# A change to a kernel

A Trainium2 kernel in raw Bass. Each change is traced through the code before it is run; then its result is given, and at the end why.

## The inputs

From the reference program:

~~~python
D_MODEL = 1024
BATCH = 1
SEQ = 256
DEPTH = 1
CTX_LEN = 256
GRID_W = 64
A_HEADS = 4
A_DK = 128
A_DV = 128
A_KW = A_HEADS * A_DK
A_VW = A_HEADS * A_DV
A_CHUNK = 64
B_GROUPS = 4
B_GW = 128
B_W = B_GROUPS * B_GW
B_CHUNK = 2 * GRID_W
D_FF = -(-8 * D_MODEL // (3 * 256)) * 256
N_MOD = 6
EPS = 1e-6
CTX_STATE_COLS = 2 * A_KW + A_VW
SPLIT_IDX = (A_KW, 2 * A_KW, 2 * A_KW + A_VW, 3 * A_KW + A_VW, 3 * A_KW + 2 * A_VW,
             3 * A_KW + 2 * A_VW + B_W, 3 * A_KW + 2 * A_VW + 2 * B_W,
             3 * A_KW + 2 * A_VW + 2 * B_W + D_MODEL)
IN_COLS = 3 * A_KW + 2 * A_VW + 2 * B_W + 2 * D_MODEL
DEPTH_2 = 2
N_MIXERS = 2
N_SB_LAYERS = (DEPTH_2 + 1) // 2
N_MLA_LAYERS = DEPTH_2 // 2
Q_BLOCK = 128
SB_HEADS = 16
SB_HEAD_DIM = D_MODEL // SB_HEADS
MLA_HEADS = 16
MLA_Q_LORA = 256
MLA_KV_LORA = 128
MLA_NOPE_DIM = 64
MLA_ROPE_DIM = 32
MLA_V_DIM = 64
ROPE_THETA = 10000.0
D_FF_2 = 2816
FFN_RESIDUAL_WEIGHT = 0.5
N_NORMS_PER_LAYER = 6
def setup_inputs(seed=0):
    out = dict(first_inputs(seed))
    for name, value in second_inputs(seed + 1).items():
        if name != "x":
            out[name + "_2"] = value
    return out
def setup_inputs(seed=0):
    import zlib
    import numpy as np
    out = dict(_drawn_inputs(seed))
    spreads = {}
    factors = {'ctx': 4.762,
     'c_ctx': 6.229,
     'b_mod': 3.159,
     'g_norm_a': 2.827,
     'ln_v_g': 5.714,
     'ln_v_b': 36.357,
     'b_s': 3.184,
     'mla_q_norm_2': 3.235}
    for name, (base, spread) in spreads.items():
        noise = np.random.default_rng([zlib.crc32(name.encode()), seed]).standard_normal(out[name].shape)
        drawn = base * np.exp(spread * noise) if base else spread * noise
        out[name] = __import__('jax').numpy.asarray(drawn.astype(out[name].dtype))
    for name, factor in factors.items():
        out[name] = (out[name] * factor).astype(out[name].dtype)
    return out
~~~

## The kernel

This version passes the check below. Parts that the changes do not touch are left out, as marked.

~~~python
from contextlib import ExitStack
import concourse.bass as bass
from concourse import mybir
F32 = mybir.dt.float32
F32R = mybir.dt.float32r
I32 = mybir.dt.int32
ALU = mybir.AluOpType
ACT = mybir.ActivationFunctionType
AX = mybir.AxisListType.X
P = 128
T = 256
D = 1024
KD = D // P
FT = 22
# ... lines 15 to 18 left out
UP = 44
FFN = {0: 0, 1: 1, 3: 2, 4: 3, 6: 4}
# ... lines 21 to 50 left out
class Values:
    def __init__(self):
        self.value, self.count, self.sems, self.known = {}, {}, {}, False
    def sig(self, kind, *of):
        n = self.count[kind] = self.count.get(kind, 0) + 1
        assert self.value.setdefault((kind, *of), n) == n, (kind, of)
        return (self.sems.get(kind), 1)
    def at(self, kind, *of):
        return (self.sems[kind], self.value[kind, *of]) if self.known else (None, 0)
# ... lines 60 to 63 left out
class Ring:
# ... lines 65 to 69 left out
    def take(self, name, free):
        n = len(self.tiles)
        while self.i % n in self.held:
            self.i += 1
        z, self.i = self.i % n, self.i + 1
        before = self.free.get(z)
        self.place[name], self.free[z] = z, free
        return self.tiles[z], before
# ... lines 78 to 81 left out
    def of(self, name):
        return self.tiles[self.place.get(name, 0)]
# ... lines 84 to 89 left out
class Port:
    def __init__(self, eng):
        self.eng, self.met = eng, {}
    def wait_ge(self, sem, value):
        if sem is not None and self.met.get(sem.num, 0) < value:
            self.met[sem.num] = value
            self.eng.wait_ge(sem, value)
def build(nc, a, out):
    plan = weight_plan()
    chunk = {(kind, i): j for j, (kind, i, _) in enumerate(plan)}
    ctx = ExitStack()
    with ctx:
# ... lines 102 to 114 left out
        MOD = fixed("MOD", 96, shape=[P, 48, 2])
        VEC = fixed("VEC", 64)
        LBV = fixed("LBV", 48)
        STA = at_("STA", [P, 16, 8], silc_at)
        RP = fixed("RP", 16, shape=[P, 8, 2])
# ... lines 120 to 142 left out
        BANK = Ring([ctx.enter_context(nc.psum_tensor(f"PS{i}", [P, 512], F32)) for i in range(8)])
# ... lines 144 to 154 left out
        FIRST = tuple(range(KD))
# ... lines 156 to 160 left out
        HH = ph("HH", 0, [P, KD, T], F32R)
        HL = ph("HL", 8, [P, KD, T], F32R)
        HCH = ph("HCH", 16, [P, KD, T], F32R)
        HCL = ph("HCL", 24, [P, KD, T], F32R)
# ... lines 165 to 196 left out
        AH = ph("AH", 80, [P, 8, T], F32R)
        AL = ph("AL", 88, [P, 8, T], F32R)
# ... lines 199 to 208 left out
        TN = Ring([ph(f"TN{i}", 72 + 2 * i, [P, 512]) for i in range(2)])
# ... lines 210 to 243 left out
        PT = Ring([ph(f"PT{i}", 88 + 2 * i, [P, 512]) for i in range(3)])
# ... lines 245 to 250 left out
        MSC = 1.0 / 96 ** 0.5
# ... lines 252 to 258 left out
        def four(t):
            return t.rearrange("p (a b) -> p a b", a=4)
# ... lines 261 to 264 left out
        def bc(v, n=64):
            return v.unsqueeze(2).to_broadcast([P, v.shape[1], n])
        def G2(layer, i, k, n):
            c = S_NG2 + (layer * 6 + i) * 8 + k
            return SM[:, c:c + n]
        V = Values()
        sig, at = V.sig, V.at
# ... lines 272 to 279 left out
        BEFORE = {1: (0, 0), 2: (0, 2), 3: (0, 4), 4: (1, 0), 5: (1, 2), 6: (1, 4)}
# ... lines 281 to 284 left out
        def after(name):
            return at(*name) if name else (None, 0)
        def bank(name, free):
            tile, before = BANK.take(name, free)
            return tile, after(before)
# ... lines 290 to 295 left out
        def pe_program(pe, e):
# ... lines 297 to 313 left out
            def gate_step(src, k, *tiles):
                xh, xl, low = ((HH, HL, "hl"), (HCH, HCL, "hcl"))[src]
# ... lines 316 to 318 left out
                for i in tiles:
# ... lines 320 to 324 left out
                    for t in range(2):
                        o_ = b[:, t * T:(t + 1) * T]
# ... lines 327 to 427 left out
            def gla_scores(dr):
                b, empty = bank(("gs", dr), ("gsc", dr))
# ... lines 430 to 439 left out
                for z in range(2):
                    b, empty = bank(("kt", dr, z), ("ktc", dr, z))
# ... lines 442 to 447 left out
            def gla_states(dr):
                b3 = []
                for z in range(3):
                    b, empty = bank(("gst", dr, z), ("ss", dr, 2, 3))
# ... lines 452 to 462 left out
            def gla_out(dr):
                b2 = []
                for z in range(2):
                    b, empty = bank(("go", dr, z), ("o", dr, z))
# ... lines 467 to 471 left out
                for t in range(2):
                    for h in range(4):
                        hs = slice(h * P, (h + 1) * P)
# ... lines 475 to 485 left out
            for z in range(4):
                b, empty = bank(("kc", z), ("kcc", z))
# ... lines 488 to 493 left out
            for dr in range(2):
                b, empty = bank(("s0", dr), ("s0c", dr))
# ... lines 496 to 527 left out
            for z in range(2):
                b, empty = bank(("ob", z), ("om", z))
# ... lines 530 to 539 left out
            for g in range(4):
                b, empty = bank(("sg", g), ("sgd", g))
# ... lines 542 to 555 left out
            for which, (kind, low) in enumerate((("wpa", "al"), ("wpb", "bl"))):
                xh, xl = AH[:, 4 * which:4 * which + 4, :], AL[:, 4 * which:4 * which + 4, :]
                for c in range(2):
                    for t2 in range(2):
                        name = ("mg", which, c, t2)
                        b, empty = bank(name, ("mgd", "a" if which == 0 else "b", c, t2))
                        pe.wait_ge(*at("dve", low))
                        pe.wait_ge(*empty)
                        for t in range(2):
                            for k in range(4):
                                w, wl, split = weights(kind, 2 * c + k // 2)
                                pe.wait_ge(*split)
                                s = slice(k % 2 * 512 + (2 * t2 + t) * P, k % 2 * 512 + (2 * t2 + t) * P + P)
                                m = three(b[:, t * T:(t + 1) * T], w[:, s], wl[:, s], xh[:, k, :], xl[:, k, :], k == 0,
                                          k == 3)
# ... lines 571 to 577 stand in the diff
                for y in range(4):
                    m = e.transpose(o_[:, y * P:(y + 1) * P], src[:, (4 * z + y) * P:(4 * z + y + 1) * P], IDN)
                m.then_inc(*sig("xt", b, h, z))
            def turn_gated(v, j, h):
                o_, empty = bank(("gt", v, j, h), ("gl", v, j, h))
                gg = GG.of(("gg", v, j, h))
                pe.wait_ge(*at("gg", v, j, h))
                pe.wait_ge(*empty)
                for y in range(2):
                    m = e.transpose(o_[:, y * P:(y + 1) * P], gg[:, y * P:(y + 1) * P], IDN)
# ... lines 588 to 590 left out
            def wide(name, kind, i, h, free, lh, ll, first, last):
                w, wl, split = weights(kind, i)
                pe.wait_ge(*split)
                if first:
                    for n in range(2):
                        o_, empty = bank((*name, h, n), free(n))
# ... lines 597 to 603 left out
            def narrow(name, kind, i, h, free, first, last, between=None, n=512):
                w, wl, split = weights(kind, i)
                pe.wait_ge(*split)
                if first:
                    o_, empty = bank(name, free)
                    pe.wait_ge(*empty)
                o_ = BANK.of(name)
                for y in range(2):
                    k = 2 * (i % 4) + y
                    l, ll = XH[:, k, h * P:(h + 1) * P], XL[:, k, h * P:(h + 1) * P]
                    s = slice(y * n, (y + 1) * n)
                    e.matmul(o_[:, 0:n], l, w[:, s], start=(k == 0), stop=False, skip_group_check=True)
                    e.matmul(o_[:, 0:n], l, wl[:, s], start=False, stop=False, skip_group_check=True)
                    m = e.matmul(o_[:, 0:n], ll, w[:, s], start=False, stop=(k == KD - 1), skip_group_check=True)
# ... lines 618 to 636 left out
            def out_step(name, kind, xh, xl, low, free):
                def step(p, h):
                    pe.wait_ge(*low(p, h))
                    m = wide((name,), kind, p, h, lambda n: free(h, n), xh[:, p, h * P:(h + 1) * P],
                             xl[:, p, h * P:(h + 1) * P], p == 0, p == KD - 1)
# ... lines 642 to 645 left out
            def ffn(v):
                def step(p, h):
# ... lines 648 to 651 left out
                    if p < UP:
                        j, c = p // 4, p % 4
                        pe.wait_ge(*at("xl", v, h, min(c, 2)))
                        m = narrow(("up", v, j, h), "up", UP * FFN[v] + p, h, ("gg", v, j, h), c == 0, c == 3, between)
                        if h or c == 3:
                            m.then_inc(*sig("up", v, p, h))
                        used[chunk["up", UP * FFN[v] + p]] = ("up", v, p, 1)
# ... lines 659 to 673 left out
            def sv_step(p, h):
                n, c = p // 4, p % 4
                pe.wait_ge(*at("xl", 2, h, min(c, 2)))
# ... lines 677 to 680 left out
            def rows_spread(b):
                o_, empty = bank(("rk", b), ("rkc", b))
                pe.wait_ge(*at("rr", b, 1, "x"))
                pe.wait_ge(*empty)
                turned_rows(o_, RP[:, b, :], 0, 2).then_inc(*sig("rk", b))
            def first_heads():
                rows_spread(2)
                pair("sbqk", 0, ("sqk", 0), ("qk", 0, 1), XH, XL, at("xl", 2, 1, 2))
            lagged(KD, sv_step, 2, None, first_heads)
            def sb_back(h):
                p0 = 64 * (h % 2)
                if h % 2 == 0:
                    b, empty = bank(("sbo", h // 2), ("ol", 2, h // 2))
# ... lines 694 to 711 left out
            def sb_scores(h):
                p0, qk = 64 * (h % 2), QK.of(("qk", h // 2))
                b, empty = bank(("sbs", h), ("aw", h))
# ... lines 715 to 721 left out
            for pr in range(10):
                if 1 <= pr < 8:
                    pair("sbqk", pr, ("sqk", pr), ("qk", pr, 1), XH, XL, at("xl", 2, 1, 2))
# ... lines 725 to 746 left out
            o_, empty = bank(("ktab",), ("act", "ktab"))
# ... lines 748 to 752 left out
            def mla_step(p, h):
                pe.wait_ge(*at("xl", 5, h, min(p, 2)))
# ... lines 755 to 758 left out
            def latents_turned(h):
                o_, empty = bank(("ct", h), ("kr", h))
# ... lines 761 to 765 left out
            def keys(h, z):
                w, wl, split = weights("mlakv", 0)
                o_, empty = bank(("kk", h, z), ("kf", h, z, 1))
# ... lines 769 to 777 left out
            def values(h):
# ... lines 779 to 782 left out
                for n in range(2):
                    o_, empty = bank(("vl", h, n), ("dve" if n else "act", "vl", h))
# ... lines 785 to 789 left out
            def queries(x):
                o_, empty = bank(("mq", x), ("qf", x))
# ... lines 792 to 801 left out
            def scores(h, i):
                o_, empty = bank(("ms", h, i), ("ex", h, i, 1 if h else 3))
# ... lines 804 to 818 left out
            def weights_turned(h, i):
                o_, empty = bank(("mt", h, i), ("pt", h, i))
# ... lines 821 to 826 left out
            def mixed(h, i):
                g = i // 2 if h else i
                if h == 0 or i % 2 == 0:
                    o_, empty = bank(("mo", h, g), ("ot", h, g))
                    pe.wait_ge(*empty)
                o_, pt = BANK.of(("mo", h, g)), PT.of(("pt", h, i))
# ... lines 833 to 843 left out
            def mixed_turned(h, z):
                o_, empty = bank(("ott", h, z), ("ol", 5, h, z))
# ... lines 846 to 921 left out
        def act_program(ac, e):
            cursor = [0]
            def split(last):
                while cursor[0] <= min(last, len(plan) - 1):
                    j = cursor[0]
                    if plan[j][0] == "mod":
                        cursor[0] += 1
                        continue
                    s, c = slot[j], plan[j][2]
                    ac.wait_ge(s_raw[s], 16 * (j // SLOTS + 1))
                    e.activation(WH[s][:, 0:c], RAW[s][:, 0:c], ACT.Copy).then_inc(*sig("hi", j))
                    cursor[0] += 1
            def split_to(kind, i):
                split(chunk[kind, i if kind == "mod" else 2 * i + 1] + 5)
            def rows_in(n):
                e.dma_start(GROW[n % 2][:, :], a["grow"][n:n + 1, :].to_broadcast([P, D])).then_inc(s_grow[n % 2], 16)
            def roots(nm, src, ready):
# ... lines 939 to 943 left out
                e.activation(RS[nm], SSQ[nm], ACT.Sqrt, bias=EPSV, scale=1.0 / D).then_inc(*sig("act", "rs", nm))
# ... lines 945 to 947 left out
            def halves(k):
                ac.wait_ge(*at("dve", "hn", k))
                e.activation(HH[:, k, :], XF[:, k, :], ACT.Identity, bias=MOD[:, k, 0:1], scale=1.0).then_inc(*sig("hh", k))
            def context_halves(k):
                ac.wait_ge(*at("dve", "hcn", k))
                e.activation(HCH[:, k, :], XC[:, k, :], ACT.Identity, bias=MOD[:, k, 1:2],
                             scale=1.0).then_inc(*sig("hch", k))
            def mod_rows(i):
                mr, before = MR.take(("mr", i), ("modt", i))
                ac.wait_ge(*at("modp", i))
                ac.wait_ge(*after(before))
# ... lines 959 to 984 left out
            rows_in(0)
# ... lines 986 to 1035 left out
            def gla_exps(dr):
# ... lines 1037 to 1042 left out
                e.activation(E0[:, :, :], DD[:, :, :], ACT.Exp, scale=s).then_inc(*sig("ge", dr, 0))
                e.activation(E1[:, :, :], DD[:, :, :], ACT.Exp, scale=-s).then_inc(*sig("ge", dr, 1))
# ... lines 1045 to 1050 left out
            def gla_scores(dr):
# ... lines 1052 to 1054 left out
                e.activation(SC[:, :, :], four(BANK.of(("gs", dr))[:, :]), ACT.Copy).then_inc(*sig("gsc", dr))
# ... lines 1056 to 1062 left out
            for z in range(4):
                ac.wait_ge(*at("kc", z))
                e.activation(Kc[:, 2 * z:2 * z + 2, :], two(BANK.of(("kc", z))[:, :]),
                             ACT.Copy, scale=-1.0).then_inc(*sig("kcc", z))
# ... lines 1067 to 1083 left out
            rows_in(1)
# ... lines 1085 to 1096 left out
            e.activation(ST[:, 16:18], ST[:, 13:17:2], ACT.Sqrt, bias=EPSV, scale=1.0).then_inc(*sig("act", "ln rs"))
            ac.wait_ge(*at("dve", "on"))
            e.activation(ST[:, 24:32], ST[:, 40:48], ACT.Sqrt, bias=EPSV, scale=1.0 / P).then_inc(*sig("act", "on rs"))
# ... lines 1100 to 1132 left out
            def square_of(b, h, n):
                sta = STA[:, 2 * b + h, :]
                if b < 2 and n:
                    ac.wait_ge(*at("xa", b, h, 0))
                    e.activation(JUNK[:, :], X[:, h, :], ACT.Square, accum_out=sta[:, 0:1]).then_inc(*sig("sq", b, h, 1))
                elif b >= 2:
                    banks, end = block_end(b, h)
                    ac.wait_ge(*(at("y", b, h, 1) if n else end))
                    e.activation(JUNK[:, n * 512:(n + 1) * 512], BANK.of(banks[n])[:, :], ACT.Square,
                                 accum_out=sta[:, n:n + 1]).then_inc(*sig("sq", b, h, n))
            def root(b, h):
                sta = STA[:, 2 * b + h, :]
                ac.wait_ge(*(at("sq", b, h, 1) if b < 2 else at("rr", b, h, "sum")))
                s = sta[:, 0:1] if b < 2 else sta[:, 2:3]
# ... lines 1147 to 1155 stand in the diff
            def scale_of_input(b, h):
                sta = STA[:, 2 * b + h, :]
                ac.wait_ge(*at("x", b, h, 1))
# ... lines 1159 to 1164 stand in the diff
                square_of(b, 0, 0)
                if b == 6:
                    between()
                square_of(b, 0, 1)
                root(b, 0)
                if b == 6:
                    split(c0 + 2)
                    turned(b, 0, 0)
                    turned(b, 0, 1)
                    split(c0 + 4)
                elif b < 7:
                    split(c0 + 4)
                    turned(b, 0, 0)
                    if b > 1:
                        turned(b, 0, 1)
                square_of(b, 1, 0)
                if b < 2:
                    turned(b, 0, 1)
                square_of(b, 1, 1)
# ... lines 1184 to 1199 stand in the diff
                sl, before = SL.take(("sl", v, j, h), ("gg", v, j, h))
                ac.wait_ge(*at("up", v, 4 * j + 3, h))
                ac.wait_ge(*after(before))
                g = BANK.of(("up", v, j, h))[:, 0:T]
                if v:
                    ac.wait_ge(*at("rr", v, h, "x"))
                    m = e.activation(sl[:, :], g, ACT.Silu, scale=RP[:, v, h:h + 1])
                else:
# ... lines 1208 to 1213 left out
            def ffn(v):
                e.preload_act_table_set("silu_and_others")
                c0 = chunk["up", UP * FFN[v]]
                for p in range(UP + FT):
# ... lines 1218 to 1222 left out
                    split(c0 + p + AHEAD)
# ... lines 1224 to 1231 left out
            def angles():
                ac.wait_ge(*at("dve", "ang", 7))
                e.activation(SIN[:, :], ANG[:, :], ACT.Sin).then_inc(*sig("act", "sin"))
                e.activation(NN[:, :], ANG[:, :], ACT.Abs).then_inc(*sig("act", "abs"))
                ac.wait_ge(*at("act", "abs"))
                e.activation(COS[:, :], NN[:, :], ACT.Sin, bias=PIV, scale=-1.0).then_inc(*sig("act", "cos"))
                e.activation(IDNR[:, :], IDN, ACT.Copy)
                e.activation(NEGR[:, :], NEGM, ACT.Copy).then_inc(*sig("act", "mask"))
# ... lines 1240 to 1246 stand in the diff
            boundary(2, chunk["sbv", 0])
            def values_kept(n, h):
                ac.wait_ge(*at("sv", 4 * n + 3, h))
                ac.wait_ge(*at("rr", 2, h, "x"))
                e.activation(VT[:, h, n * 512:(n + 1) * 512], BANK.of(("sv", n, h))[:, :], ACT.Copy,
                             scale=RP[:, 2, h:h + 1]).then_inc(*sig("svc", n, h))
            def rows_kept_of(b, dst):
                ac.wait_ge(*at("rk", b))
# ... lines 1255 to 1269 left out
            for pr in range(10):
                if 1 <= pr <= 8:
                    hs = (2 * pr - 2, 2 * pr - 1)
                    for h in hs:
                        ab, before = AB.take(("ab", h), ("ln", h))
                        ac.wait_ge(*at("sbs", h))
                        ac.wait_ge(*after(before))
                        e.activation(ab[:, :], BANK.of(("sbs", h))[:, 0:384], ACT.Abs).then_inc(*sig("ab", h, 0))
                    for h in hs:
                        ab = AB.of(("ab", h))
                        ac.wait_ge(*at("ab", h, 0))
                        e.activation(ab[:, :], ab[:, :], ACT.Exp, scale=-1.0).then_inc(*sig("ab", h, 1))
                    for h in hs:
                        ln, before = LNB.take(("ln", h), ("sp_", h))
                        ac.wait_ge(*at("ab", h, 1))
                        ac.wait_ge(*after(before))
                        e.activation(ln[:, :], AB.of(("ab", h))[:, :], ACT.Ln, bias=ONE[:, 0:1]).then_inc(*sig("ln", h))
                ahead = chunk["sbqk", 0] + min(2 * pr + max(5, min(pr + 2, 9)), 26)
                split(ahead - 2)
                if 1 <= pr <= 8:
                    for h in hs:
                        hi, before = SPH.take(("sp", h), ("sbm", h))
                        ac.wait_ge(*at("spm", h, 1))
                        ac.wait_ge(*after(before))
# ... lines 1294 to 1297 left out
                if 1 <= pr <= 8:
                    for h in hs:
                        aw, before = AW.take(("aw", h), ("sbo", h))
                        ac.wait_ge(*at("sbm", h))
                        ac.wait_ge(*after(before))
                        e.activation(aw[:, :], BANK.of(("sbs", h))[:, 0:384], ACT.Exp).then_inc(*sig("aw", h))
            e.preload_act_table_set("sqrt_and_others")
            boundary(3, chunk["up", UP * FFN[3]])
            e.dma_start(POS[:, :], a["pos"].to_broadcast([P, T])).then_inc(s_pos, 16)
            ffn(3)
            boundary(4, chunk["up", UP * FFN[4]])
            ffn(4)
            def latents(h):
                b, nrm = BANK.of(("mp", h)), NRM[:, h, :]
                ac.wait_ge(*at("mp", 3, h))
                ac.wait_ge(*at("lat", h, "scale"))
                e.activation(JUNK[:, 0:256], b[:, 0:256], ACT.Square, scale=nrm[:, 0:1], accum_out=nrm[:, 2:3])
                e.activation(JUNK[:, 256:384], b[:, 256:384], ACT.Square, scale=nrm[:, 1:2],
                             accum_out=nrm[:, 3:4]).then_inc(*sig("lsq", h))
                ac.wait_ge(*at("lsq", h))
                e.activation(nrm[:, 4:6], nrm[:, 2:4], ACT.Sqrt, bias=EPSV, scale=1.0).then_inc(*sig("lrq", h))
            def latents_turned(h):
                hs = slice(h * P, (h + 1) * P)
                ac.wait_ge(*at("cg", h))
                e.activation(KR[:, hs], BANK.of(("ct", h))[:, 384:512], ACT.Copy, scale=MSC).then_inc(*sig("kr", h))
                e.activation(CH[:, :, hs], TN.of(("cg", h))[:, 0:384].rearrange("p (a b) -> p a b", a=3),
                             ACT.Copy).then_inc(*sig("ch", h))
            def keys_kept(h, z):
                hs = slice(h * P, (h + 1) * P)
                ac.wait_ge(*at("kk", h, z))
                for y in range(2):
                    r = NOPE[y]
                    e.activation(KF[r, 8 * z + y:8 * z + 8:2, hs], four(BANK.of(("kk", h, z))[r, :]), ACT.Copy,
                                 scale=MSC).then_inc(*sig("kf", h, z, y))
# ... lines 1332 to 1343 left out
            def weighed(h, i):
                px, before = PX.take(("px", h, i), ("mt", h, i))
                b, mx = BANK.of(("ms", h, i)), MX.of(("mx", h, i))
                ac.wait_ge(*at("mx", h, i))
                ac.wait_ge(*after(before))
                n = T if h else P
                for y in range(2 if h else 4):
                    s = slice(y * n, (y + 1) * n)
                    e.activation(px[:, s], b[:, s], ACT.Exp, bias=mx[:, y:y + 1],
                                 scale=1.0).then_inc(*sig("ex", h, i, y))
            def weights_turned(h, i):
                pt, before = PT.take(("pt", h, i), ("mo", h, i))
                ac.wait_ge(*at("mt", h, i))
                ac.wait_ge(*after(before))
                e.activation(pt[:, :], BANK.of(("mt", h, i))[:, :], ACT.Copy).then_inc(*sig("pt", h, i))
            def mixed_turned(h, z):
                ac.wait_ge(*at("ott", h, z))
                e.activation(MOH[:, 4 * z:4 * z + 4, h * P:(h + 1) * P], four(BANK.of(("ott", h, z))[:, :]),
# ... lines 1362 to 1369 left out
            boundary(5, chunk["mla", 0], first_latents)
# ... lines 1371 to 1415 left out
            split(chunk["up", UP * FFN[6] + 1])
# ... lines 1417 to 1419 left out
        def dve_program(dv, e):
            cursor = [0]
            def split(last):
                while cursor[0] <= min(last, len(plan) - 1):
                    j = cursor[0]
                    if plan[j][0] == "mod":
                        cursor[0] += 1
                        continue
                    s, c = slot[j], plan[j][2]
                    dv.wait_ge(*at("hi", j))
                    e.tensor_tensor(WL[s][:, 0:c], RAW[s][:, 0:c], WH[s][:, 0:c].bitcast(F32),
                                    ALU.subtract).then_inc(*sig("lo", j))
                    cursor[0] += 1
# ... lines 1433 to 1438 left out
            def mod_added(i):
                dv.wait_ge(*at("modt", i))
                b = BANK.of(("modt", i))
                if i // 4 in (2, 5):
                    n, c = i // 4 // 3, slice(i % 4 * T, i % 4 * T + T)
                    dv.wait_ge(s_grow[n], 16)
                    e.tensor_tensor(GROW[n][:, c], b[:, 0:T], GROW[n][:, c], ALU.add).then_inc(*sig("mod", i))
                else:
                    c0, step = (i, KD) if i in FIRST else (2 * i, 1)
                    e.tensor_tensor(MOD[:, c0:c0 + step + 1:step, :], two(b[:, 0:4]),
                                    SM[:, S_BMOD + c0:S_BMOD + c0 + step + 1:step].unsqueeze(2).to_broadcast([P, 2, 2]),
                                    ALU.add).then_inc(*sig("mod", i))
# ... lines 1451 to 1453 left out
            def mod_rows(i):
# ... lines 1455 to 1457 left out
                dv.wait_ge(*after(before))
# ... lines 1459 to 1464 left out
            def scale_of(name, dst, gcol, mcol, which, n):
                e.tensor_scalar(VEC[:, dst:dst + n], MOD[:, mcol:mcol + n, which], 1.0, None,
                                ALU.add).then_inc(*sig("dve", name, dst, "+"))
# ... lines 1468 to 1505 left out
            e.tensor_tensor(L(0), L(1), L(2), ALU.add).then_inc(*sig("dve", "lb", 2))
# ... lines 1507 to 1511 left out
            e.tensor_scalar(L(5), L(4), -1.0, 1.0, ALU.mult, ALU.add).then_inc(*sig("dve", "lb", 5))
# ... lines 1513 to 1533 left out
            for src, dst in enumerate((FX, FC)):
                for c in range(4):
                    dv.wait_ge(*at("fs", src, c))
                    for t in range(2):
                        i = 2 * c + t
                        e.tensor_scalar(dst[:, i, :], dst[:, i, :], OMLB(i), LB(i), ALU.mult,
                                        ALU.add).then_inc(*sig("fm", src, i))
# ... lines 1541 to 1544 left out
            for i in range(8):
                e.tensor_tensor_scan(Pc[:, i, :], ONE[:, 0:1].to_broadcast([P, T]), Lc[:, i, :], 0.0, ALU.mult,
                                     ALU.add).then_inc(*sig("dve", "pcs", i))
            split_to("win", 6)
            for i in range(4):
                dv.wait_ge(*at("dve", "pcs", i))
                e.tensor_scalar(Pc[:, i, :], Pc[:, i, :], -1.0, Pc[:, i, T - 1:T], ALU.mult,
                                ALU.add).then_inc(*sig("dve", "pcr", i))
# ... lines 1553 to 1567 left out
            def gla_sums(dr):
                F = FX[:, 4 * dr:4 * dr + 4, :]
                dv.wait_ge(*at("lg", dr))
                e.tensor_scalar(F, F, -1.0, 1.0, ALU.mult, ALU.add).then_inc(*sig("dve", "k1", dr))
# ... lines 1572 to 1574 left out
                for h in range(4):
                    e.tensor_tensor_scan(PF[:, h, :], RM[:, :], LG[:, h, :], 0.0, ALU.mult,
                                         ALU.add).then_inc(*sig("pf", dr, h))
# ... lines 1578 to 1583 left out
                e.tensor_tensor(c16(DD), c16(LG if dr else PF), bc(HV), ALU.subtract).then_inc(*sig("dd", dr, 0))
# ... lines 1585 to 1607 left out
            def gla_states(dr):
# ... lines 1609 to 1614 left out
                for z, n in enumerate([0, 1, 2] if dr == 0 else [3, 2, 1]):
                    for h in range(4):
# ... lines 1617 to 1620 left out
                        e.scalar_tensor_tensor(SS[:, 3 * h + z, :], prev, AV[:, 4 * h + n:4 * h + n + 1], b[:, c:c + P],
                                               ALU.mult, ALU.add).then_inc(*sig("ss", dr, z, h))
            def gla_out(dr):
                dv.wait_ge(*at("go", dr))
                for t in range(2):
# ... lines 1626 to 1628 left out
                    else:
                        dv.wait_ge(*at("o", 0, t))
                        e.tensor_tensor(O[:, t, :], O[:, t, :], b[:, :], ALU.add).then_inc(*sig("o", 1, t))
            split_to("win", 8)
            gla_sums(0)
            for dr in range(2):
                dv.wait_ge(*at("s0", dr))
                e.tensor_copy(S0[:, 4 * dr:4 * dr + 4, :], four(BANK.of(("s0", dr))[:, :])).then_inc(*sig("s0c", dr))
# ... lines 1637 to 1669 left out
            e.tensor_reduce(ST[:, 40:48], eight(OSQ), AX, ALU.add).then_inc(*sig("dve", "on"))
# ... lines 1671 to 1674 left out
            for t in range(2):
# ... lines 1676 to 1680 left out
                e.tensor_tensor(GV[:, t, :], GV[:, t, :], ROW[:, 1, :], ALU.add).then_inc(*sig("dve", "lnv", t, 2))
# ... lines 1682 to 1684 left out
            e.tensor_tensor(eight(O), eight(O), bc(ST[:, 32:40], P), ALU.mult).then_inc(*sig("dve", "on o"))
# ... lines 1686 to 1704 left out
            for g in range(4):
                ta, before = TA.take(("sgd", g), ("sgm", g))
                dv.wait_ge(*at("sg", g))
                dv.wait_ge(*after(before))
                e.tensor_tensor(two(ta[:, :]), two(BANK.of(("sg", g))[:, 0:T]),
                                ROW[:, 2, g * P:(g + 1) * P].unsqueeze(1).to_broadcast([P, 2, P]),
                                ALU.add).then_inc(*sig("sgd", g))
# ... lines 1712 to 1731 left out
            def merged(c, t2):
# ... lines 1733 to 1738 left out
                e.tensor_tensor(MG[:, mt:mt + 2, :], MG[:, mt:mt + 2, :], GB[:, mt:mt + 2, :],
                                ALU.add).then_inc(*sig("mgd", "s", c, t2))
# ... lines 1741 to 1757 left out
            scale_of("vf", 40, S_GFFN, 32, 0, 8)
            def updates(b, h):
                (banks, end), (grow, come) = block_end(b, h), rows_of(b)
                dv.wait_ge(*end)
                dv.wait_ge(*come)
                if b < 2:
                    dv.wait_ge(*at("mod", 12 * b + 11))
                for n in (1, 0):
                    y, before = Y.take(("y", b, h, n), ("xa" if b < 2 else "x", b, h, n))
                    dv.wait_ge(*after(before))
                    if b >= 2 and n == 0:
                        dv.wait_ge(*at("sq", b, h, 0))
                    e.tensor_tensor(y[:, :], BANK.of(banks[n])[:, :], grow[:, n * 512:(n + 1) * 512],
                                    ALU.mult).then_inc(*sig("y", b, h, n))
            def added(b, h):
                if b < 2:
                    dv.wait_ge(s_x, 16)
                    for n in (1, 0):
                        x = X[:, h, n * 512:(n + 1) * 512]
                        dv.wait_ge(*at("y", b, h, n))
                        e.tensor_tensor(x, x, Y.of(("y", b, h, n))[:, :], ALU.add).then_inc(*sig("xa", b, h, n))
            def sum_of(b, h):
                sta = STA[:, 2 * b + h, :]
                if b >= 2:
                    dv.wait_ge(*at("sq", b, h, 1))
                    e.tensor_tensor(sta[:, 2:3], sta[:, 0:1], sta[:, 1:2], ALU.add).then_inc(*sig("rr", b, h, "sum"))
            def inverse(b, h):
                dv.wait_ge(*at("rq", b, h))
                e.reciprocal(STA[:, 2 * b + h, 4:5], STA[:, 2 * b + h, 3:4]).then_inc(*sig("rr", b, h))
            def renewed(b, h, n):
                c = slice(n * 512, (n + 1) * 512)
                x, r = X[:, h, c], STA[:, 2 * b + h, 4:5]
                dv.wait_ge(*at("rr", b, h))
                if b == 0:
                    if n == 0:
                        XN.take(("x", h), None)
                    m = e.tensor_scalar(XN.of(("x", h))[:, c], x, r, None, ALU.mult)
                elif b == 1:
                    dv.wait_ge(s_grow[0], 32)
                    m = e.scalar_tensor_tensor(x, x, r, GROW[0][:, c], ALU.mult, ALU.mult)
                else:
# ... lines 1799 to 1819 stand in the diff
                dv.wait_ge(*at("xh", b, h, q))
                e.tensor_tensor(XL[:, s[0], s[1]], four(TN.of(("tn", b, h, q // 2))[:, :])[:, o % 4:o % 4 + n, :],
                                XH[:, s[0], s[1]].bitcast(F32), ALU.subtract).then_inc(*sig("xl", b, h, q))
            def turned(b, h, z):
                for q in (2,) if z else (0, 1):
                    low_halves(b, h, q)
            def scale_of_input(b, h):
                dv.wait_ge(*at("rq", b, h, "x"))
                e.reciprocal(RP[:, b, h:h + 1], STA[:, 2 * b + h, 6:7]).then_inc(*sig("rr", b, h, "x"))
            def scale_of_latents(h):
                dv.wait_ge(*at("rr", 5, h, "x"))
# ... lines 1831 to 1836 stand in the diff
                    between()
                added(b, 0)
                if b < 2:
                    split(c0 + 3)
                sum_of(b, 0)
                inverse(b, 0)
                renewed(b, 0, 0)
                renewed(b, 0, 1)
                if b == 6:
                    split(c0 + 2)
                    scaled(b, 0, 0)
                    turned(b, 0, 0)
                    scaled(b, 0, 1)
                    turned(b, 0, 1)
                    split(c0 + 3)
                elif 1 < b < 6:
                    split(c0 + 3)
                    scaled(b, 0, 0)
                    scaled(b, 0, 1)
                    turned(b, 0, 0)
                elif b < 2:
                    split(c0 + 3)
                    scaled(b, 0, 0)
                    turned(b, 0, 0)
                    scaled(b, 0, 1)
                updates(b, 1)
                if b < 6:
                    turned(b, 0, 1)
                added(b, 1)
                sum_of(b, 1)
                if b < 7:
                    split(c0 + 4)
                inverse(b, 1)
                renewed(b, 1, 0)
                renewed(b, 1, 1)
                if b < 7:
                    if b < 2:
                        scaled(b, 1, 0)
                        split(c0 + 5)
                        turned(b, 1, 0)
                        if b:
                            scale_of_input(b, 0)
                        scaled(b, 1, 1)
                        turned(b, 1, 1)
                    else:
                        split(c0 + 5)
                        scale_of_input(b, 0)
                        if b == 5:
                            scale_of_latents(0)
                        scaled(b, 1, 0)
                        scaled(b, 1, 1)
                        turned(b, 1, 0)
                        turned(b, 1, 1)
                    if b == 5:
                        between()
                    split(c0 + 6)
                    if b:
                        scale_of_input(b, 1)
            def gate(v, j, h):
                gg, before = GG.take(("gg", v, j, h), ("gt", v, j, h))
                dv.wait_ge(*at("sl", v, j, h))
                dv.wait_ge(*after(before))
                u, sl = BANK.of(("up", v, j, h))[:, T:2 * T], SL.of(("sl", v, j, h))
# ... lines 1900 to 1904 left out
            def gated(v, j, h):
                hs = slice(h * P, (h + 1) * P)
# ... lines 1907 to 1909 left out
            def ffn(v):
                c0 = chunk["up", UP * FFN[v]]
                for p in range(UP + FT):
# ... lines 1913 to 1921 left out
                    split(c0 + p + AHEAD)
                    if p == UP + 7 and v == 3:
                        angles()
            def angles():
# ... lines 1926 to 1930 left out
                e.tensor_scalar(NN[:, :], ANG[:, :], 0.15915494309189535, 12582912.0, ALU.mult,
                                ALU.add).then_inc(*sig("dve", "ang", 2))
                dv.wait_ge(*at("dve", "ang", 2))
                e.tensor_scalar(NM[:, :], NN[:, :], 12582912.0, None, ALU.subtract).then_inc(*sig("dve", "ang", 3))
                for z, c in enumerate((6.28125, 0.0019340515136718750, 1.2556659146e-06)):
                    dv.wait_ge(*at("dve", "ang", 3 + z))
                    e.scalar_tensor_tensor(ANG[:, :], NM[:, :], -c, ANG[:, :], ALU.mult,
                                           ALU.add).then_inc(*sig("dve", "ang", 4 + z))
                dv.wait_ge(*at("dve", "ang", 6))
                e.tensor_scalar(ANG[:, :], ANG[:, :], 3.1415925, -3.1415925, ALU.min, ALU.max).then_inc(*sig("dve", "ang", 7))
                dv.wait_ge(*at("act", "sin"))
                dv.wait_ge(*at("act", "mask"))
                for z, p0 in enumerate((64, 0)):
                    r = slice(p0 + 32, p0 + 64)
                    e.memset(TAB[64 - p0:128 - p0, z, :], 1.0)
                    e.tensor_copy(TAB[p0:p0 + 32, z, :], COS[p0:p0 + 32, :])
                    m = e.tensor_scalar(TAB[r, z, :], SIN[r, :], CST[r, C_SGN:C_SGN + 1], None, ALU.mult)
# ... lines 1948 to 1954 stand in the diff
            boundary(2, chunk["sbv", 0])
            dv.wait_ge(*at("dn", 1, FT - 1, 1))
            e.tensor_scalar(NU[:, 0, :], TRI, -1.0, None, ALU.mult)
            e.tensor_scalar(NU[:, 1, :], ONE, -1.0, None, ALU.mult).then_inc(*sig("dve", "nu"))
            for p in range(KD):
                split(chunk["sbv", 0] + p + AHEAD)
            split(chunk["sbqk", 0] + 4)
            def heads_out(pr):
# ... lines 1963 to 1965 left out
            for pr in range(10):
                if 1 <= pr <= 8:
                    for h in (2 * pr - 2, 2 * pr - 1):
                        sp, before = SPB.take(("sp_", h), ("spl", h))
                        dv.wait_ge(*at("ln", h))
                        dv.wait_ge(*after(before))
                        e.scalar_tensor_tensor(sp[:, :], BANK.of(("sbs", h))[:, 0:384], 0.0, LNB.of(("ln", h))[:, :],
                                               ALU.max, ALU.add).then_inc(*sig("sp_", h))
                    for h in (2 * pr - 2, 2 * pr - 1):
                        lo, before = SPL.take(("sp", h), ("sbm", h))
                        dv.wait_ge(*at("sph", h))
                        dv.wait_ge(*after(before))
                        e.tensor_tensor(lo[:, :], SPB.of(("sp_", h))[:, :], SPH.of(("sp", h))[:, :].bitcast(F32),
                                        ALU.subtract).then_inc(*sig("spl", h))
                if pr < 8:
                    qk, before = QK.take(("qk", pr), ("sbs", 2 * pr + 1))
# ... lines 1982 to 1984 left out
                    dv.wait_ge(*after(before))
# ... lines 1986 to 1991 left out
            boundary(3, chunk["up", UP * FFN[3]])
            ffn(3)
            boundary(4, chunk["up", UP * FFN[4]])
            ffn(4)
            def latents(h):
                b, nrm, rp = BANK.of(("mp", h)), NRM[:, h, :], RP[:, 5, h:h + 1]
                dv.wait_ge(*at("lrq", h))
                e.reciprocal(nrm[:, 6:8], nrm[:, 4:6]).then_inc(*sig("lat", h, "inverse"))
# ... lines 2000 to 2002 left out
                dv.wait_ge(*at("lat", h, "inverse"))
# ... lines 2004 to 2008 left out
                e.tensor_tensor(four(CN[:, h, 384:512]), KRT[:, h, 0:32].unsqueeze(1).to_broadcast([P, 4, 32]),
                                KRT[:, h, 32:64].unsqueeze(1).to_broadcast([P, 4, 32]),
                                ALU.add).then_inc(*sig("cn", h, 3))
            def latents_gained(h):
                cg, before = TN.take(("cg", h), ("cl", h))
                dv.wait_ge(*at("ct", h))
                dv.wait_ge(*after(before))
                e.tensor_tensor(cg[:, 0:384].rearrange("p (a b) -> p a b", a=3),
                                BANK.of(("ct", h))[:, 0:384].rearrange("p (a b) -> p a b", a=3),
                                bc(SM[:, S_QN:S_QN + 3], P), ALU.mult).then_inc(*sig("cg", h))
            def latents_low(h):
                hs = slice(h * P, (h + 1) * P)
                dv.wait_ge(*at("ch", h))
                e.tensor_tensor(CL[:, :, hs], TN.of(("cg", h))[:, 0:384].rearrange("p (a b) -> p a b", a=3),
# ... lines 2023 to 2032 left out
            def greatest(h, i):
                mx, before = MX.take(("mx", h, i), ("ex", h, i, 1 if h else 3))
                dv.wait_ge(*at("ms", h, i))
                dv.wait_ge(*after(before))
                v = (two if h else four)(BANK.of(("ms", h, i))[:, :])
                e.tensor_reduce(mx[:, 0:2 if h else 4], v, AX, ALU.max, negate=True).then_inc(*sig("mx", h, i))
            def mixed(h, g):
                rd, before = RD.take(("rd", h, g), ("ot", h, g))
                v = BANK.of(("mo", h, g))[:, 0:260].rearrange("p (a b) -> p a b", b=65)
                dv.wait_ge(*at("mo", h, 2 * g + 1 if h else g))
                dv.wait_ge(*after(before))
                e.reciprocal(rd[:, :], v[:, :, 64]).then_inc(*sig("rd", h, g))
                dv.wait_ge(*at("rd", h, g))
                e.tensor_tensor(four(OT[:, h, g * T:(g + 1) * T]), v[:, :, 0:64], bc(rd[:, :], 64),
                                ALU.mult).then_inc(*sig("ot", h, g))
            def mixed_turned(h, z):
                s = (slice(4 * z, 4 * z + 4), slice(h * P, (h + 1) * P))
                dv.wait_ge(*at("oh", 5, h, z))
                e.tensor_tensor(MOL[:, s[0], s[1]], four(BANK.of(("ott", h, z))[:, :]), MOH[:, s[0], s[1]].bitcast(F32),
# ... lines 2052 to 2054 left out
            boundary(5, chunk["mla", 0], lambda: latents(0))
# ... lines 2056 to 2100 left out
            split(chunk["up", UP * FFN[6] + 1])
            boundary(6, chunk["up", UP * FFN[6]], lambda: mixed_turned(1, 1))
            ffn(6)
            boundary(7, None)
# ... lines 2105 to 2123 left out
        def sp_program(sp, e):
# ... lines 2125 to 2139 left out
            e.dma_start(X[:, :, :], a["xt"]).then_inc(s_x, 16)
# ... lines 2141 to 2162 left out
        for program, engine in zip(programs, (nc.tensor, nc.scalar, nc.vector, nc.gpsimd, nc.sync)):
            program(Port(engine), engine)
def kernel(**inputs):
# ... lines 2166 to 2214 left out
    up = [g["w_up"][0]] + list(g["ffn_w_in_2"].reshape(4, D, 2 * FT * P))
# ... lines 2216 to 2257 left out
~~~

## The check

Each version is built for the chip and then run in the instruction-level simulator with its race detector on. The run must end, and the outputs must be finite and agree with the reference within bounds. A version can fail by a data race, a semaphore race, a deadlock, NaN or inf, wrong values, a read of memory that it has not written, or a refusal by the build. The simulator fills memory that was never written with NaN and refuses most reads of bytes that still belong to an earlier tile. The race detector takes semaphore waits and drains, with what follows from them, as order. Queue order serves between TensorE's matmuls and transposes, except in the row-tile case below; on another engine it does not order a compute instruction's write after an earlier compute instruction's read, whatever the distance. It also counts as data races, when nothing orders them, two engines on one PSUM bank and 32-partition quadrant, reads included; two matmuls from different row tiles of one tiling mode into one bank and quadrant; and two Pool instructions in which different Q7 cores both read or both write the same 16 partitions, the cores being counted from each operand's start partition. A wait on an engine's compute instruction covers its earlier compute instructions. Most reads of SBUF or PSUM bytes last written under another tensor's name are refused, padding included.

## Change 1, to the kernel above

~~~diff
--- before.py
+++ after.py
@@ -571,7 +571,7 @@
                         m.then_inc(*sig(*name))
                     used[chunk[kind, 2 * c]] = used[chunk[kind, 2 * c + 1]] = name
             def turn(b, h, z):
-                o_, empty = bank(("xt", b, h, z), ("tn", b, h, z))
+                o_, empty = bank(("xt", b, h, z), ("tn", b, h, z) if b else ("tn1", h) if z else ("tn", 0, h, 1))
                 src = XN.of(("x", h)) if b == 0 else X[:, h, :]
                 pe.wait_ge(*at("x", b, h, z))
                 pe.wait_ge(*empty)
@@ -1147,9 +1147,23 @@
                 half = b in HALVED
                 e.activation(sta[:, 3:4], s, ACT.Sqrt, bias=EPS4 if half else EPSV,
                              scale=(4.0 if half else 1.0) / D).then_inc(*sig("rq", b, h))
+            def scaled(h):
+                tn, o_ = TN.of(("tn", 0, h, 1)), BANK.of(("xt", 0, h, 1))
+                ac.wait_ge(*at("xt", 0, h, 1))
+                if h:
+                    ac.wait_ge(*at("xl", 0, 0, 2))
+                ac.wait_ge(*at("dve", "vf", 40))
+                for y in range(4):
+                    c = slice(y * P, (y + 1) * P)
+                    m = e.activation(tn[:, c], o_[:, c], ACT.Identity, scale=VEC[:, 44 + y:45 + y],
+                                     bias=MOD[:, 28 + y, 0:1])
+                m.then_inc(*sig("tn1", h))
             def turned(b, h, z):
-                ac.wait_ge(*at("tn", b, h, z))
                 for q, n in ((2, 4),) if z else ((0, 2), (1, 2)):
+                    if b:
+                        ac.wait_ge(*at("tn", b, h, z))
+                    else:
+                        ac.wait_ge(*(at("tn1", h) if z else at("tn", 0, h, q)))
                     e.activation(XH[:, 2 * q:2 * q + n, h * P:(h + 1) * P],
                                  four(TN.of(("tn", b, h, z))[:, :])[:, 2 * q - 4 * z:2 * q - 4 * z + n, :],
                                  ACT.Copy).then_inc(*sig("xh", b, h, q))
@@ -1159,6 +1173,23 @@
                 e.activation(JUNK[:, :], X[:, h, :], ACT.Square, accum_out=sta[:, 5:6]).then_inc(*sig("sq", b, h, "x"))
                 ac.wait_ge(*at("sq", b, h, "x"))
                 e.activation(sta[:, 6:7], sta[:, 5:6], ACT.Sqrt, bias=EPSV, scale=1.0 / D).then_inc(*sig("rq", b, h, "x"))
+            def before_first_ffn(c0):
+                split(c0 + 3)
+                square_of(0, 0, 1)
+                root(0, 0)
+                split(c0 + 4)
+                turned(0, 0, 0)
+                scaled(0)
+                turned(0, 0, 1)
+                square_of(0, 1, 1)
+                root(0, 1)
+                split(c0 + 5)
+                turned(0, 1, 0)
+                scaled(1)
+                turned(0, 1, 1)
+                split(c0 + 6)
+                ac.wait_ge(*at("x", 0, 1, 1))
+                rows_in(2)
             def boundary(b, c0, between=None):
                 if b < 2:
                     split(c0 + 3)
@@ -1184,16 +1215,14 @@
                 root(b, 1)
                 if b < 7:
                     split(c0 + 6)
-                    if b:
-                        scale_of_input(b, 0)
+                    scale_of_input(b, 0)
                     turned(b, 1, 0)
                     turned(b, 1, 1)
                     if b == 5:
                         between()
-                    if b:
-                        scale_of_input(b, 1)
+                    scale_of_input(b, 1)
                 ac.wait_ge(*at("x", b, 1, 1))
-                for n in {0: (2,), 1: (3, 4)}.get(b, (b + 3,)):
+                for n in {1: (3, 4)}.get(b, (b + 3,)):
                     if n < 9:
                         rows_in(n)
             def gate(v, j, h):
@@ -1240,7 +1269,7 @@
             e.preload_act_table_set("sqrt_and_others")
             for p in range(KD):
                 split(chunk["wo", 0] + p + AHEAD)
-            boundary(0, chunk["up", 0])
+            before_first_ffn(chunk["up", 0])
             ffn(0)
             boundary(1, chunk["up", UP])
             ffn(1)
@@ -1799,21 +1828,25 @@
                     dv.wait_ge(*at("y", b, h, n))
                     m = e.scalar_tensor_tensor(x, Y.of(("y", b, h, n))[:, :], r, x, ALU.mult, ALU.add)
                 m.then_inc(*sig("x", b, h, n))
+            def first_scaled(h):
+                tn, before = TN.take(("tn", 0, h, 0), ("xl", 0, h, 1))
+                TN.take(("tn", 0, h, 1), ("xl", 0, h, 2))
+                dv.wait_ge(*at("xt", 0, h, 0))
+                dv.wait_ge(*after(before))
+                dv.wait_ge(*at("dve", "vf", 40))
+                for k in range(4):
+                    c = slice(k * P, (k + 1) * P)
+                    m = e.tensor_scalar(tn[:, c], BANK.of(("xt", 0, h, 0))[:, c], VEC[:, 40 + k:41 + k],
+                                        MOD[:, 24 + k, 0:1], ALU.mult, ALU.add)
+                    if k % 2:
+                        m.then_inc(*sig("tn", 0, h, k // 2))
             def scaled(b, h, z):
                 tn, before = TN.take(("tn", b, h, z), ("xl", b, h, 2 if z else 1))
                 k0 = 4 * z
                 dv.wait_ge(*at("xt", b, h, z))
                 dv.wait_ge(*after(before))
-                if b == 0:
-                    dv.wait_ge(*at("dve", "vf", 40))
-                    for k in range(k0, k0 + 4):
-                        c = slice((k - k0) * P, (k - k0 + 1) * P)
-                        m = e.tensor_scalar(tn[:, c], BANK.of(("xt", b, h, z))[:, c], VEC[:, 40 + k:41 + k],
-                                            MOD[:, 24 + k, 0:1], ALU.mult, ALU.add)
-                else:
-                    m = e.tensor_tensor(four(tn[:, :]), four(BANK.of(("xt", b, h, z))[:, :]),
-                                        bc(G2(*BEFORE[b], k0, 4), P), ALU.mult)
-                m.then_inc(*sig("tn", b, h, z))
+                e.tensor_tensor(four(tn[:, :]), four(BANK.of(("xt", b, h, z))[:, :]), bc(G2(*BEFORE[b], k0, 4), P),
+                                ALU.mult).then_inc(*sig("tn", b, h, z))
             def low_halves(b, h, q):
                 n, o = (4, 4) if q == 2 else (2, 2 * q)
                 s = (slice(o, o + n), slice(h * P, (h + 1) * P))
@@ -1831,6 +1864,27 @@
                 for z, dim in enumerate((256, 128)):
                     m = e.tensor_scalar(NRM[:, h, z:z + 1], RP[:, 5, h:h + 1], dim ** -0.5, None, ALU.mult)
                 m.then_inc(*sig("lat", h, "scale"))
+            def before_first_ffn(c0):
+                updates(0, 0)
+                added(0, 0)
+                split(c0 + 3)
+                inverse(0, 0)
+                renewed(0, 0, 0)
+                renewed(0, 0, 1)
+                first_scaled(0)
+                turned(0, 0, 0)
+                updates(0, 1)
+                turned(0, 0, 1)
+                added(0, 1)
+                split(c0 + 4)
+                inverse(0, 1)
+                renewed(0, 1, 0)
+                renewed(0, 1, 1)
+                first_scaled(1)
+                turned(0, 1, 0)
+                split(c0 + 5)
+                turned(0, 1, 1)
+                split(c0 + 6)
             def boundary(b, c0, between=None):
                 updates(b, 0)
                 if b == 6:
@@ -1948,7 +2002,7 @@
                 m.then_inc(*sig("dve", "tab"))
             for p in range(KD):
                 split(chunk["wo", 0] + p + AHEAD)
-            boundary(0, chunk["up", 0])
+            before_first_ffn(chunk["up", 0])
             ffn(0)
             boundary(1, chunk["up", UP])
             ffn(1)
~~~

### Trace

1. The diff, hunk by hunk.
 - PE `turn`: the bank-free name for `("xt", 0, h, z)` becomes `("tn1", h)` for z=1 and `("tn", 0, h, 1)` for z=0.
 - ACT: new `scaled(h)` reads the PSUM bank `xt 0,h,1`, VEC columns 44..47 and MOD rows 28..31. It writes a TN tile and signals the new kind `tn1`.
 - ACT `turned`: the wait moves into the q loop.
 - ACT: new `before_first_ffn` (split, squares, roots, turns, `rows_in(2)`).
 - ACT `boundary`: the `if b` tests and the entry 0 of the row table go.
 - ACT call: `boundary(0, ...)` is replaced.
 - DVE: new `first_scaled(h)`; `scaled` loses its b==0 arm.
 - DVE: new `before_first_ffn`, and its call.

2. Signal counting. `sig` asserts that each name gets the same count in both tracings. For b=0, kind `tn` had four increments, all DVE. In `first_scaled`, `if k % 2: m.then_inc(*sig("tn", 0, h, k // 2))` fires at k=1 (name 0,h,0) and k=3 (name 0,h,1), for h=0 then 1. That is values 1, 2, 3, 4, still all DVE, so later `tn` values start at 5 as before. `tn1` gets 1 and 2, both from ACT. Each kind therefore has one producer engine and a monotone count, and no wait can be met by a foreign increment. How a semaphore is made for a kind is in left-out lines; one kind is added.

3. Meaning of the old name. `("tn", 0, h, 1)` used to mean z=1 and now means the second half of z=0. Does any printed reader use it the old way? `turn` uses it to free the z=0 bank: k=3 is the last read of that bank, so the name comes at the right time. `turned` waits `at("tn", 0, h, q)` for q=0,1: q=0 copies tile columns 0..255 (k=0,1) and q=1 columns 256..511 (k=2,3). Both agree with `k // 2`. For z=1 it waits `tn1`. The reuse of the name holds up in all printed places.

4. TN slots. The ring has two tiles. Say the cursor starts at slot 0: `first_scaled(0)` takes slot 0 for (0,0,0) and slot 1 for (0,0,1); `first_scaled(1)` takes slot 0 again with before `("xl",0,0,1)` and slot 1 with before `("xl",0,0,2)`. DVE waits the first. The second result is thrown away by DVE, so who waits for it? ACT: `if h: ac.wait_ge(*at("xl", 0, 0, 2))`. That increment follows `low_halves(0,0,2)`, the last reader of slot 1, which itself waited `xh 0,0,2`, ACT's own read. So the write after read on slot 1 is ordered for both readers. A different starting slot swaps the two tiles and changes nothing.

5. ACT uses `TN.of(("tn",0,h,1))` although DVE takes the slot, and ACT is traced first. `place.get(name, 0)` gives 0 in a tracing where the name is absent. ACT `turned` already reads TN this way for names taken by DVE. The ring's reset is left out; the new names are taken by the same ring in the same manner, so the lookup matches.

6. First ACT write of slot 1 (h=0). Could an earlier tenant of those phase bytes still be in use? `scaled(0)` waits `xt 0,0,1`; PE did that after `at("x", 0, 0, 1)`; DVE did that after `rr 0,0`, which follows `rq 0,0`, an ACT instruction. A wait on an engine's compute instruction covers its earlier compute instructions, so the compute of PE, DVE and ACT up to `root(0,0)` is all ordered before the write. Queue order on ACT is not relied on. Earlier tenants on other engines sit in unseen lines, but the DVE waits that preceded the old write up to `x 0,0,1` reach ACT through this chain.

7. After b=0, `scaled(1,0,0)` and `scaled(1,0,1)` take slots with befores `xl 0,1,1` and `xl 0,1,2`. The latter follows `xh 0,1,2`, which follows `tn1` 1, so the ACT write and read are both ordered before DVE's overwrite.

8. Operands of `scaled`. `activation(tn, o_, Identity, scale=VEC[:, 44+y:45+y], bias=MOD[:, 28+y, 0:1])`: the [128,1] pointer operands are fp32 and the source is fp32 PSUM; the Trainium skill says ACTIVATE computes func(scale*in+bias) with pointer operands allowed. `scale_of("vf", 40, S_GFFN, 32, 0, 8)` fills VEC 40..47, so 44..47 are written. The old DVE arm for k=4..7 used VEC 40+k and MOD 24+k: the same columns. ACT waits `dve vf 40`; MOD 28..31 come from `mod_added` on DVE. The exact place is left out, but the old DVE reads had that wait as their printed cover and needed the same order. `halves` already uses Identity with a MOD bias.

9. Same-engine hazard: `turned(0,h,1)` reads the tile that `scaled` just wrote. Its wait `at("tn1", h)` is met by the last of four activations and covers the first three. XL's subtraction on DVE waits `xh 0,h,2`, which lies after `tn1` on ACT. The values are finite and written before the read.

10. PSUM. The z=0 bank is read only by DVE and the z=1 bank only by ACT, two distinct `bank` takes. ACT reads after the last of four transposes signals `xt`. The next PE writer of that bank waits `tn1`. Is the bank still read after `tn1`? `turned` reads TN, not PSUM, so no two engines meet there.

11. Deadlock, ACT against DVE. ACT: split(c0+3), square (waits `xa 0,0,0`), root, split(c0+4), turned z=0, scaled(0), turned z=1, square (waits `xa 0,1,0`), root, split(c0+5), turned, scaled(1), turned, split(c0+6). DVE: updates and added for h=0 give `xa`; split(c0+3) needs ACT's first step; inverse needs the root; renewed, first_scaled(0), turned z=0; updates(0,1); turned z=1 needs ACT `xh 0,0,2`, which needs PE's `xt 0,0,1` and nothing later from DVE; added gives `xa 0,1,0`; split(c0+4) is already done by ACT; inverse; renewed; first_scaled(1); turned(0,1,0) after ACT's split(c0+5); then split(c0+5) and turned(0,1,1). `scaled(1)` needs `xl 0,0,2`, given before `added(0,1)`. No cycle. ACT's former split(c0+6) ahead of turned(0,1,0) is now only c0+5, a weaker demand on raw slots. PE's order of turns is unchanged.

12. Removed pieces. `square_of(0,h,0)`, `sum_of(0,h)` and the b=0 input scales did nothing. `rows_in(2)` still follows `at("x", 0, 1, 1)`, after DVE's last GROW[0] read in `updates(0,1)`, and is still one increment, so the wait for 32 on `s_grow[0]` stands. `boundary(1, ...)` still issues rows 3 and 4. In later boundaries the `turned` wait inside the loop repeats harmlessly.

13. Weighing. No fault was met on any printed line. The riskiest access is ACT's second write into TN slot 1, closed by `ac.wait_ge(*at("xl", 0, 0, 2))`. The remaining risk lies in left-out lines: semaphore allocation, ring reset, and any unseen user of `("tn", 0, h, 1)`. The forecast is a pass.

Verdict before the run: it passes the check (chance of passing: 88 in 100).

### Result

The version passed the check. It also gave the right result on a Trainium2 chip.

## Why change 1 passed

A near version failed with a data race:

~~~text
PsumBankConflict: PSUM bank conflict (core 0): DVE READ(PS6) and the earlier Activation READ(PS6) both use PSUM bank 6, partitions 0-31, and nothing orders them: the earlier instruction is Activation instruction #175 and engine DVE is only synchronized with Activation instructions through #173.
Prior Instruction I-9180 : ACT Activation wait:S[s_dve]>=71 out=[dt.float32@TN0_171_set+256:[[512, 128], [1, 128]]] in=[dt.float32@PS6_set+256:[[512, 128], [1, 128]], dt.float32@MOD_52_set+52:[[96, 128], [1, 1]], dt.float32@VEC_53_set+42:[[64, 128], [1, 1]], 0] func=ActivationFunctionType.Identity 
[cut]
~~~

From that version to this one:

~~~diff
--- before.py
+++ after.py
@@ -572,5 +572,5 @@
                     used[chunk[kind, 2 * c]] = used[chunk[kind, 2 * c + 1]] = name
             def turn(b, h, z):
-                o_, empty = bank(("xt", b, h, z), ("tn", b, h, z) if b else ("xh", b, h, z + 1))
+                o_, empty = bank(("xt", b, h, z), ("tn", b, h, z) if b else ("tn1", h) if z else ("tn", 0, h, 1))
                 src = XN.of(("x", h)) if b == 0 else X[:, h, :]
                 pe.wait_ge(*at("x", b, h, z))
@@ -1148,20 +1148,21 @@
                 e.activation(sta[:, 3:4], s, ACT.Sqrt, bias=EPS4 if half else EPSV,
                              scale=(4.0 if half else 1.0) / D).then_inc(*sig("rq", b, h))
-            def scaled_pair(h, z):
-                tn, o_ = TN.of(("tn", 0, h, z)), BANK.of(("xt", 0, h, z))
-                ac.wait_ge(*at("xt", 0, h, z))
+            def scaled(h):
+                tn, o_ = TN.of(("tn", 0, h, 1)), BANK.of(("xt", 0, h, 1))
+                ac.wait_ge(*at("xt", 0, h, 1))
                 if h:
-                    ac.wait_ge(*at("xl", 0, 0, z + 1))
+                    ac.wait_ge(*at("xl", 0, 0, 2))
                 ac.wait_ge(*at("dve", "vf", 40))
-                for y in (2, 3):
-                    k, c = 4 * z + y, slice(y * P, (y + 1) * P)
-                    m = e.activation(tn[:, c], o_[:, c], ACT.Identity, scale=VEC[:, 40 + k:41 + k],
-                                     bias=MOD[:, 24 + k, 0:1])
-                m.then_inc(*sig("tna", h, z))
+                for y in range(4):
+                    c = slice(y * P, (y + 1) * P)
+                    m = e.activation(tn[:, c], o_[:, c], ACT.Identity, scale=VEC[:, 44 + y:45 + y],
+                                     bias=MOD[:, 28 + y, 0:1])
+                m.then_inc(*sig("tn1", h))
             def turned(b, h, z):
-                ac.wait_ge(*at("tn", b, h, z))
                 for q, n in ((2, 4),) if z else ((0, 2), (1, 2)):
-                    if b == 0 and q:
-                        ac.wait_ge(*at("tna", h, z))
+                    if b:
+                        ac.wait_ge(*at("tn", b, h, z))
+                    else:
+                        ac.wait_ge(*(at("tn1", h) if z else at("tn", 0, h, q)))
                     e.activation(XH[:, 2 * q:2 * q + n, h * P:(h + 1) * P],
                                  four(TN.of(("tn", b, h, z))[:, :])[:, 2 * q - 4 * z:2 * q - 4 * z + n, :],
@@ -1178,15 +1179,14 @@
                 root(0, 0)
                 split(c0 + 4)
-                for z in range(2):
-                    scaled_pair(0, z)
-                    turned(0, 0, z)
+                turned(0, 0, 0)
+                scaled(0)
+                turned(0, 0, 1)
                 square_of(0, 1, 1)
                 root(0, 1)
                 split(c0 + 5)
-                scaled_pair(1, 0)
                 turned(0, 1, 0)
-                scaled_pair(1, 1)
+                scaled(1)
+                turned(0, 1, 1)
                 split(c0 + 6)
-                turned(0, 1, 1)
                 ac.wait_ge(*at("x", 0, 1, 1))
                 rows_in(2)
@@ -1829,4 +1829,16 @@
                     m = e.scalar_tensor_tensor(x, Y.of(("y", b, h, n))[:, :], r, x, ALU.mult, ALU.add)
                 m.then_inc(*sig("x", b, h, n))
+            def first_scaled(h):
+                tn, before = TN.take(("tn", 0, h, 0), ("xl", 0, h, 1))
+                TN.take(("tn", 0, h, 1), ("xl", 0, h, 2))
+                dv.wait_ge(*at("xt", 0, h, 0))
+                dv.wait_ge(*after(before))
+                dv.wait_ge(*at("dve", "vf", 40))
+                for k in range(4):
+                    c = slice(k * P, (k + 1) * P)
+                    m = e.tensor_scalar(tn[:, c], BANK.of(("xt", 0, h, 0))[:, c], VEC[:, 40 + k:41 + k],
+                                        MOD[:, 24 + k, 0:1], ALU.mult, ALU.add)
+                    if k % 2:
+                        m.then_inc(*sig("tn", 0, h, k // 2))
             def scaled(b, h, z):
                 tn, before = TN.take(("tn", b, h, z), ("xl", b, h, 2 if z else 1))
@@ -1834,14 +1846,6 @@
                 dv.wait_ge(*at("xt", b, h, z))
                 dv.wait_ge(*after(before))
-                if b == 0:
-                    dv.wait_ge(*at("dve", "vf", 40))
-                    for k in range(k0, k0 + 2):
-                        c = slice((k - k0) * P, (k - k0 + 1) * P)
-                        m = e.tensor_scalar(tn[:, c], BANK.of(("xt", b, h, z))[:, c], VEC[:, 40 + k:41 + k],
-                                            MOD[:, 24 + k, 0:1], ALU.mult, ALU.add)
-                else:
-                    m = e.tensor_tensor(four(tn[:, :]), four(BANK.of(("xt", b, h, z))[:, :]),
-                                        bc(G2(*BEFORE[b], k0, 4), P), ALU.mult)
-                m.then_inc(*sig("tn", b, h, z))
+                e.tensor_tensor(four(tn[:, :]), four(BANK.of(("xt", b, h, z))[:, :]), bc(G2(*BEFORE[b], k0, 4), P),
+                                ALU.mult).then_inc(*sig("tn", b, h, z))
             def low_halves(b, h, q):
                 n, o = (4, 4) if q == 2 else (2, 2 * q)
@@ -1868,7 +1872,6 @@
                 renewed(0, 0, 0)
                 renewed(0, 0, 1)
-                scaled(0, 0, 0)
+                first_scaled(0)
                 turned(0, 0, 0)
-                scaled(0, 0, 1)
                 updates(0, 1)
                 turned(0, 0, 1)
@@ -1878,8 +1881,7 @@
                 renewed(0, 1, 0)
                 renewed(0, 1, 1)
-                scaled(0, 1, 0)
+                first_scaled(1)
                 turned(0, 1, 0)
                 split(c0 + 5)
-                scaled(0, 1, 1)
                 turned(0, 1, 1)
                 split(c0 + 6)
~~~

Each `xt` bank of block 0 now has one reading engine. `first_scaled` is the only reader of z=0, on DVE, with all four 128-column slices. `scaled` is the only reader of z=1, on ACT, through `o_ = ... BANK.of(("xt", 0, h, 1))`. The release names match: PE reuses the z=0 bank after `("tn", 0, h, 1)`, signalled at k=3, and the z=1 bank after `("tn1", h)`, signalled by the fourth activation.

The near version split each bank by columns instead. DVE read slices 0 and 1, and ACT's `scaled_pair` read `for y in (2, 3)`. Both waited for `xt`, and neither waited for the other's read. The message prints that ACT read: `PS6_set+256`, `VEC_53_set+42`, `MOD_52_set+52`, which is k=2 of z=0. It says the DVE read of bank 6 is synchronized with Activation only through #173, while the ACT read is #175. The DVE instruction is not printed; it is likely the near version's `scaled` reading the first two slices. Disjoint columns do not help.

The rule stands in the check and in the PSUM page of the Trainium skill: two engines on one bank and 32-partition quadrant collide, reads against reads included. The page measured ScalarE-read with VectorE-read raising `PSUM_COLLISION`.

The trace in hindsight. Step 10 decided it: "The z=0 bank is read only by DVE and the z=1 bank only by ACT" is the exact property the near version lacked. Recounted: four `tn` and two `tn1` increments for block 0, VEC columns 44 to 47 and MOD rows 28 to 31 in `scaled`.

Step 13 ranked the second TN slot as the riskiest access; the near version broke instead on an `xt` bank of block 0 read by two engines with nothing ordering the reads, a sharing that this version does not have.

Steps 2, 5, 6 and 8 leaned partly on left-out lines: semaphore allocation, the ring's reset, earlier tenants of the TN bytes, and where `mod_added` runs. Step 12 took GROW[0] as the row read by `updates(0,1)`, though `rows_of` is left out. The pass settles these for the checker, and the chip run gave the right result.

To carry over. When work on a PSUM tile is shared between VectorE and ScalarE and nothing orders their accesses, check that the split runs between banks (or quadrants) and not between columns of one bank, since two unordered reads of one bank and quadrant already conflict; then check that each bank's release names the last read by its own engine.
